# A change to a kernel

A Trainium2 kernel in Tile. Each change is traced through the code before it is run; then its result is given, and at the end why.

## The inputs

From the reference program:

~~~python
D_MODEL = 2048
BATCH = 1
SEQ = 512
DEPTH = 1
CHUNK = 64
EPS = 1e-6
M_HEADS = 4
M_DV = 256
M_DQK = 128
M_WIDTH = M_HEADS * M_DV
M_QK_WIDTH = M_HEADS * M_DQK
C_WIDTH = 1024
C_GROUPS = 8
C_KERNEL = 3
D_FF = 5504
F_KERNEL = 3
SPLIT_SIZES = (M_QK_WIDTH, M_QK_WIDTH, M_WIDTH, M_WIDTH, M_HEADS, M_HEADS,
               C_WIDTH, C_WIDTH, C_WIDTH, D_MODEL, D_MODEL)
IN_WIDTH = sum(SPLIT_SIZES)
F_GATE_OFFSET = 2 * M_QK_WIDTH + 2 * M_WIDTH + M_HEADS
kernel_name = "hybrid_mlstm_shortconv_gated_block"
_drawn_inputs = setup_inputs
def setup_inputs(seed: int = 0) -> dict:
    key = jax.random.key(seed)
    ks = jax.random.split(key, 16)
    f32 = jnp.float32
    nrm = lambda k, shape, scale: (jax.random.normal(k, shape, f32) * scale)
    x = jax.random.normal(ks[0], (BATCH, SEQ, D_MODEL), f32)
    norm_mix_g = 1.0 + nrm(ks[1], (D_MODEL,), 0.02)
    w_in = nrm(ks[2], (D_MODEL, IN_WIDTH), D_MODEL ** -0.5)
    b_in = nrm(ks[3], (IN_WIDTH,), 0.02)
    b_in = b_in.at[F_GATE_OFFSET:F_GATE_OFFSET + M_HEADS].add(jnp.linspace(3.0, 6.0, M_HEADS))
    mlstm_head_g = 1.0 + nrm(ks[4], (M_WIDTH,), 0.02)
    w_branch_m = nrm(ks[5], (M_WIDTH, D_MODEL), M_WIDTH ** -0.5)
    conv_w = nrm(ks[6], (C_KERNEL, C_WIDTH), C_KERNEL ** -0.5)
    w_branch_c = nrm(ks[7], (C_WIDTH, D_MODEL), C_WIDTH ** -0.5)
    w_out = nrm(ks[8], (D_MODEL, D_MODEL), D_MODEL ** -0.5)
    norm_ffn_g = 1.0 + nrm(ks[9], (D_MODEL,), 0.02)
    w_up = nrm(ks[10], (D_MODEL, 2 * D_FF), D_MODEL ** -0.5)
    ffn_conv_w = nrm(ks[11], (F_KERNEL, 2 * D_FF), F_KERNEL ** -0.5)
    ffn_conv_b = nrm(ks[12], (2 * D_FF,), 0.02)
    w_down = nrm(ks[13], (D_FF, D_MODEL), D_FF ** -0.5)
    norm_out_g = 1.0 + nrm(ks[14], (D_MODEL,), 0.02)
    return {"x": x, "norm_mix_g": norm_mix_g, "w_in": w_in, "b_in": b_in,
            "mlstm_head_g": mlstm_head_g, "w_branch_m": w_branch_m, "conv_w": conv_w,
            "w_branch_c": w_branch_c, "w_out": w_out, "norm_ffn_g": norm_ffn_g,
            "w_up": w_up, "ffn_conv_w": ffn_conv_w, "ffn_conv_b": ffn_conv_b,
            "w_down": w_down, "norm_out_g": norm_out_g}
def setup_inputs(seed=0):
    import zlib
    import numpy as np
    out = dict(_drawn_inputs(seed))
    spreads = {}
    factors = {'mlstm_head_g': 8.0, 'norm_ffn_g': 4.155, 'ffn_conv_b': 4.371, 'norm_out_g': 2.786}
    for name, (base, spread) in spreads.items():
        noise = np.random.default_rng([zlib.crc32(name.encode()), seed]).standard_normal(out[name].shape)
        drawn = base * np.exp(spread * noise) if base else spread * noise
        out[name] = __import__('jax').numpy.asarray(drawn.astype(out[name].dtype))
    for name, factor in factors.items():
        out[name] = (out[name] * factor).astype(out[name].dtype)
    return out
~~~

## The kernel

This version passes the check below. Parts that the changes do not touch are left out, as marked.

~~~python
from collections import deque
from contextlib import ExitStack
import concourse.bass as bass
import concourse.tile as tile
from concourse import mybir
from concourse.masks import make_identity
from concourse._compat import with_exitstack
F32 = mybir.dt.float32
F32R = mybir.dt.float32r
AF = mybir.ActivationFunctionType
ALU = mybir.AluOpType
P = 128
T = 512
H2 = T // 2
D = 2048
KD = D // P
HEADS = 4
DV = 256
FF = 5504
NF = FF // P
EPS = 1e-6
QK_SCALE = 128.0 ** -0.5
C_Q, C_K, C_O, C_CB, C_CC, C_CH, C_GM, C_GC = 0, 4, 8, 16, 24, 32, 40, 56
SW = 256
NS = 7
NW = NS * SW
RAW = 6
NC = NW // 2
ACTS = 8
ALONE = ((0, 0), (1, 0))
CHUNKS = [(0, 3), (12, 3), (24, 4)]
K_LAST = 40
PRODUCTS = [(1, 0, 0, 0), (6, 4, 0, 1), (5, 3, 1, 0), (4, 2, 1, 1), (2, 1, 2, 0), (3, 6, 2, 1)]
P1 = (0, 5)
def kpair(c):
    q, r = divmod(c, 2)
    return 4 * q + r, 4 * q + 2 + r
class Item:
    def __init__(self, load, nq, xs, post, pre=None, eight=None):
        self.load, self.nq, self.xs, self.post, self.pre, self.eight = load, nq, xs, post, pre, eight
        self.p1_start, self.urgent, self.done = True, False, False
        self.set = self.num = self.z = self.buf = None
        self.early = False
        self.p1_end = 2 * nq - (3 if eight == nq - 1 else 1)
class Task:
    def __init__(self, load, sums, hi, lo, ready=None):
        self.load, self.sums, self.hi, self.lo, self.ready = load, sums, hi, lo, ready
        self.wh = self.wl = None
        self.raw, self.cost, self.plain, self.after_end, self.pre = None, (0.8, 2.05), False, None, None
        self.done, self.behind, self.lag = False, 2, 4
@with_exitstack
def tile_block(ctx: ExitStack, tc: tile.TileContext, xT, w1, w_v0, w_v1, w_v2, w_bm, w_bc, w_out, w_up, w_down,
               par, b_if, b_v, outT):
    nc = tc.nc
    V, A, G, PE, SP = nc.vector, nc.scalar, nc.gpsimd, nc.tensor, nc.sync
    const = ctx.enter_context(tc.tile_pool(name="const", bufs=1))
    actp = ctx.enter_context(tc.tile_pool(name="act", bufs=ACTS))
    wp = ctx.enter_context(tc.tile_pool(name="w", bufs=3))
    psum = ctx.enter_context(tc.tile_pool(name="ps", bufs=1, space=bass.MemoryType.PSUM))
    dram = ctx.enter_context(tc.tile_pool(name="dram", bufs=1, space=bass.MemoryType.DRAM))
    ctx.enter_context(tc.manual_schedule())
    uid = [0]
    def nm(s):
        uid[0] += 1
        return f"{s}_{uid[0]}"
    def f(ap):
        return ap.bitcast(F32)
    def C(shape, dt, s):
        return const.tile(shape, dt, tag=s, name=s)
    def slots(t):
        return t.rearrange("p (s n) -> p s n", n=SW)
    def two(ap):
        return ap.unsqueeze(1).to_broadcast([P, 2, ap.shape[-1]])
# ... lines 74 to 81 left out
    def col(base, j): return pcol[:, base + j:base + j + 1]
    def g_mix(j): return col(0, j)
    def g_ffn(j): return col(16, j)
    def g_out(j): return col(32, j)
    def g_head(j): return col(48, j)
    def cw_neg(tap, j): return pneg[:, 8 * tap + j:8 * tap + j + 1]
    def bias(blk): return col(80, blk)
    def fwc(which, j): return col(152 + 2 * NF * which, j)
    def fw_neg(which, j): return pneg[:, 24 + NF * which + j:24 + NF * which + j + 1]
    bank = [psum.tile([P, T], F32, tag=f"bank{i}", name=f"bank{i}") for i in range(8)]
    P_BANK, SIDE = bank[3], bank[7]
    SETS = (bank[0:3], bank[4:7])
# ... lines 94 to 96 left out
    def D_(shape, s):
        return dram.tile(shape, F32, name=s)
# ... lines 99 to 105 left out
    def noop():
        pass
    def store(dst, src, key=None):
        def fn():
            A.dma_start(dst, src)
            stored.add(key)
        late.append(fn)
    def add_to(dst, src, key):
        def fn():
            G.dma_start(dst, src, accum_op=ALU.add)
            stored.add(key)
        late.append(fn)
    def pair_ap(d, a, b):
        return d[a:b + 1:b - a].rearrange("j p t -> p j t")
    def sb_pair(t):
        return t[:, :2 * T].rearrange("p (j t) -> p j t", j=2)
    def eight_task(it, q):
        t = Task(None, None, None, None)
        t.wh, t.wl = [None, None], [None, None]
        def load():
            t.raw = wp.tile([P, NW], F32, tag="raw", name=nm("raw"), bufs=RAW)
            it.load(t.raw, q, True)
        def blk(b, r):
            return t.raw[:, :4 * SW].rearrange("p (b s r n) -> p b s r n", b=2, s=2, r=2)[:, b, :, r]
        def at(w, b):
            return w[:, b * SW:(b + 1) * SW].rearrange("p (s n) -> p s n", n=P)
        def hi(r):
            w = t.wh[r] = wp.tile([P, NC], F32R, tag="wh", name=nm("wh"), bufs=4)
            A.activation(at(w, 0), blk(0, r), AF.Copy)
            A.activation(at(w, 1), blk(1, r), AF.Copy, scale=-1.0)
        def lo(r):
            w = t.wl[r] = wp.tile([P, NC], F32R, tag="wl", name=nm("wl"), bufs=3)
            V.tensor_sub(at(w, 0), blk(0, r), at(f(t.wh[r]), 0))
            V.scalar_tensor_tensor(at(w, 1), blk(1, r), -1.0, at(f(t.wh[r]), 1), op0=ALU.mult, op1=ALU.subtract)
            if r:
                t.raw = None
        t.load, t.sums, t.hi, t.lo = load, [], hi, lo
        t.cost = (0, 1.5)
        return t
    def weight_task(it, q):
        if q == it.eight:
            return eight_task(it, q)
        t = Task(None, None, None, None)
        t.wh, t.wl = [None, None], [None, None]
        def load():
            t.raw = wp.tile([P, NW], F32, tag="raw", name=nm("raw"), bufs=RAW)
            it.load(t.raw, q, (it.num, q) in ALONE)
        def s13():
            x = slots(t.raw)
            V.tensor_add(x[:, 4:6], x[:, 0:4:3], two(x[:, 2]))
        def s2():
            x = slots(t.raw)
            V.tensor_add(x[:, 6], x[:, 5], x[:, 0])
        def s4():
            x = slots(t.raw)
            V.tensor_add(x[:, 2], x[:, 6], x[:, 1])
        def half(r):
            return slots(t.raw)[:, :, r * P:(r + 1) * P]
        def seven(w):
            return w.rearrange("p (s n) -> p s n", n=P)
        def hi(r):
            t.wh[r] = wp.tile([P, NC], F32R, tag="wh", name=nm("wh"), bufs=4)
            A.activation(seven(t.wh[r]), half(r), AF.Copy)
        def lo(r):
            t.wl[r] = wp.tile([P, NC], F32R, tag="wl", name=nm("wl"), bufs=3)
            V.tensor_sub(seven(t.wl[r]), half(r), seven(f(t.wh[r])))
            if r:
                t.raw = None
        t.load, t.sums, t.hi, t.lo = load, [s2, s4], hi, lo
        if (it.num, q) in ALONE:
            t.sums = [s13, s2, s4]
        return t
    def fill(raw, srcs):
        def at(i):
            return raw[:, i * SW:(i + 1) * SW].rearrange("p (k n) -> p k n", n=P)
        a11, a12, a21, a22 = srcs
        SP.dma_start(at(4), a11)
        SP.dma_start(at(5), a22)
        for i in (4, 5):
            G.dma_start(at(i), a21, accum_op=ALU.add)
    def tiles_load(w, n1, n2, k0=0):
        def load(raw, q, bare=False):
            if not bare:
                fill(raw, [w[n, :, k0 + 4 * q + i:k0 + 4 * q + i + 2, :] for n in (n1, n2) for i in (0, 2)])
            src = w[n1:n2 + 1:n2 - n1, :, k0 + 4 * q:k0 + 4 * q + 4, :]
            SP.dma_start(raw[:, :4 * SW].rearrange("p (b m) -> p b m", b=2), src.rearrange("b p k n -> p b (k n)"))
        return load
    def rows_load(w, c0):
        def load(raw, q, bare=False):
            fill(raw, [w[:, 4 * q + i:4 * q + i + 2, c0 + b * P:c0 + (b + 1) * P] for b in range(2) for i in (0, 2)])
            for b in range(2):
                SP.dma_start(raw[:, 2 * b * SW:2 * (b + 1) * SW].rearrange("p (k n) -> p k n", n=P),
                             w[:, 4 * q:4 * q + 4, c0 + b * P:c0 + (b + 1) * P])
        return load
    def cell_mm(it, q, r, t):
        c = 2 * q + r
        x = it.xs[c]
        first, last = c == 0, c == 2 * it.nq - 1
        def three(ps, ws, xs, start, stop=last):
            h, l = (w[r][:, ws * P:(ws + 1) * P] for w in (t.wh, t.wl))
            xh, xl = (x[:, b + xs * SW:b + xs * SW + SW] for b in (0, NW))
            PE.matmul(ps, h, xh, start=start, stop=False, skip_group_check=True)
            PE.matmul(ps, h, xl, start=False, stop=False, skip_group_check=True)
            PE.matmul(ps, l, xh, start=False, stop=stop, skip_group_check=True)
        if q == it.eight:
            assert not first
            for k in range(2):
                for ws, xs, b, half in ((k, 2 * k, 0, 0), (k, 2 * k + 1, 2, 0), (2 + k, 2 * k + 1, 1, 1), (2 + k, 4 + k, 2, 1)):
                    three(SETS[it.set][b][:, half * H2:(half + 1) * H2], ws, xs, False, last and k == 1)
            t.wh[r] = t.wl[r] = None
            return
        def p1():
            three(P_BANK[:, it.set * H2:(it.set + 1) * H2], *P1, first and it.p1_start, c == it.p1_end)
        if last:
            p1()
        for ws, xs, b, half in PRODUCTS:
            three(SETS[it.set][b][:, half * H2:(half + 1) * H2], ws, xs, first and half == 0)
        if not last:
            p1()
        t.wh[r] = t.wl[r] = None
    def evac_first(it):
        A.activation(it.z[:, SW:2 * SW], P_BANK[:, it.set * H2:(it.set + 1) * H2], AF.Copy)
    def evac_ops(it):
        z = slots(it.z)
        b0, b1, b2 = (slots(b) for b in SETS[it.set])
        return [lambda: V.tensor_add(z[:, 0:4:3], b0, two(z[:, 1])),
                lambda: V.tensor_add(z[:, 1:3], b1, two(z[:, 3])),
                lambda: V.tensor_add(z[:, 3], b1[:, 0], z[:, 2]),
                lambda: V.tensor_add(z[:, 1:3], b2, z[:, 1:3])]
    def cell_task(xs, c, d, scale=None, key=None, eight=False):
        k1, k2 = kpair(c) if isinstance(c, int) else c
        t = Task(None, None, None, None)
        def new_raw():
            t.raw = wp.tile([P, NW], F32, tag="raw", name=nm("xraw"), bufs=RAW)
        def load():
            new_raw()
            for dst, k in zip(t.two(), (k1, k2)):
                SP.dma_start(dst, d[k])
        def two_k():
            return (t.raw[:, :T], t.raw[:, T:2 * T]) if eight else (t.raw[:, 5 * SW:], t.raw[:, :2 * SW])
        def scaled():
            for ap, k in zip(two_k(), (k1, k2)):
                A.activation(ap, ap, AF.Copy, scale=scale(k))
        def diff():
            x = slots(t.raw)
            V.tensor_sub(x[:, 4:6], x[:, 0:4:2], x[:, 1:4:2])
        def t3():
            x = slots(t.raw)
            V.tensor_sub(x[:, 2:4], x[:, 1:6:4], two(x[:, 6]))
        def e():
            x = slots(t.raw)
            V.scalar_tensor_tensor(x[:, 4], x[:, 3], -1.0, x[:, 1], op0=ALU.mult, op1=ALU.subtract)
        def t4():
            x = slots(t.raw)
            V.scalar_tensor_tensor(x[:, 6], x[:, 4], -1.0, x[:, 0], op0=ALU.mult, op1=ALU.subtract)
        def hi():
            t.act = actp.tile([P, 2 * NW], F32R, tag="act", name=nm("act"))
            A.activation(t.act[:, :m], t.raw[:, :m], AF.Copy)
        def lo():
            V.tensor_sub(t.act[:, NW:NW + m], t.raw[:, :m], f(t.act[:, :m]))
            t.raw = None
            xs[t.cell] = t.act
            t.act = None
        t.load, t.sums, t.hi, t.lo, t.new_raw = load, [diff] if eight else [t3, e, t4], hi, lo, new_raw
        t.two, m = two_k, 6 * SW if eight else NW
        if scale:
            t.pre, t.behind = scaled, 1
        t.cost = (0.65, 1.7) if eight else (1.35, 1.95)
        t.ready = (lambda: all(k in stored for k in key)) if key else None
        return t
    def direct_cell(xs, c, it, d=None, scale=None, key=None, eight=False):
        t = cell_task(xs, c, d, None, key, eight)
        cell_t3, cell_load = t.sums[0], t.load
        k1, k2 = kpair(c)
        def load():
            if d is not None:
                cell_load()
            else:
                t.new_raw()
        def t3():
            assert it.done
            a, b = t.two()
            V.tensor_add(a, a, it.z[:, :T])
            V.tensor_sub(b, b, it.z[:, T:])
            it.z_read = True
            cell_t3()
        def scaled():
            assert it.done
            for ap, z, k in zip(t.two(), (it.z[:, :T], it.z[:, T:]), (k1, k2)):
                A.activation(ap, z, AF.Copy, scale=scale(k))
            it.z_read = True
        it.z_read = False
        t.load = load
        if d is not None:
            t.sums = [t3] + t.sums[1:]
        else:
            t.pre, t.behind = scaled, 3
        t.cost = (t.cost[0] + (1.35 if d is not None else 0), t.cost[1])
        t.after_end = it
        return t
    small = {}
    def sm(s, n=4):
        if s not in small:
            small[s] = C([P, n], F32, s)
        return small[s]
    def rsqrt_a(src, scale, eps, n):
        v, y = sm("nv")[:, :n], sm("ny")[:, :n]
        if isinstance(eps, float):
            V.tensor_scalar(v, src, scale, eps, op0=ALU.mult, op1=ALU.add)
        else:
            V.scalar_tensor_tensor(v, src, scale, eps, op0=ALU.mult, op1=ALU.add)
        A.activation(y, v, AF.Sqrt)
    def rsqrt_b(dst, n):
        v, y, t = sm("nv")[:, :n], sm("ny")[:, :n], sm("nt")[:, :n]
        V.reciprocal(y, y)
        V.tensor_mul(t, y, y)
        V.tensor_mul(t, t, v)
        V.tensor_scalar(t, t, -0.5, 1.5, op0=ALU.mult, op1=ALU.add)
        V.tensor_mul(dst, y, t)
    rs1 = sm("rs1")
    def sum_tokens(ps, sq, n, nt, first, last):
        for b in range(n):
            for t in range(nt):
                o = (b * nt + t) * P
                PE.matmul(ps[:, t:t + 1], sq[:, o:o + P], ones[:, 0:1], start=first and b + t == 0,
                          stop=last and b == n - 1, skip_group_check=True)
    def rows_stages(ps, dst, diag, nt=4):
        def cols_a():
            rsqrt_a(ps[:, :nt], 1.0 / D, EPS, nt)
        def cols_b():
            rsqrt_b(rs1[:, :nt], nt)
            for t in range(nt):
                V.tensor_scalar(diag[:, t * P:(t + 1) * P], ident, rs1[:, t:t + 1], None, op0=ALU.mult)
        def rows_pe():
            PE.matmul(SIDE[:, :nt * P], ones, diag[:, :nt * P], start=True, stop=True)
        def rows_post():
            A.activation(dst[:, :nt * P], SIDE[:, :nt * P], AF.Copy)
        return cols_a, cols_b, rows_pe, rows_post
    combos = [(cs, ct) for cs in range(4) for ct in range(cs, 4)]
    ccol, ecol = C([P, 12, 4], F32, "ccol"), C([P, 4, 4], F32, "ecol")
    GATE, GATE1 = SETS[1][2], SETS[1][1][:, :H2]
    gb = [mA[:, :T], mA[:, T:2 * T], mB[:, :T], mB[:, T:2 * T], mC, z2[:, :T], z2[:, T:]]
    gst = mC[:, :KD * 8].rearrange("p (k n) -> p k n", n=8)
    gates = {}
    def gate_weights():
        held[0] = 1
        gwt = wp.tile([P, NW], F32R, tag="raw", name="gw", bufs=RAW)
        gw = gates["w"] = gwt[:, :640].rearrange("p (i n) -> p i n", n=160)
        G.memset(f(gwt[:, :640]), 0.0)
        for h in range(HEADS):
            src = gst.rearrange("p k (z h) -> p h k z", h=4)[:, h]
            hi, lo, nh, nl = (gw[:, i, 32 * h:32 * h + 32].rearrange("p (k z) -> p k z", z=2) for i in range(4))
            A.activation(hi, src, AF.Copy)
            V.tensor_sub(lo, src, f(hi))
            A.activation(nh, f(hi), AF.Copy, scale=-1.0)
            A.activation(nl, f(lo), AF.Copy, scale=-1.0)
    def gate_mm(c, x):
        k1, k2 = kpair(c)
        first, last = c == 0, c == KD // 2 - 1
        def st(i, k):
            return gates["w"][:, i, 2 * k:2 * k + P]
        def xs(s, n, b):
            return x[:, b + s * SW:b + (s + n) * SW]
        for n, (i, b) in enumerate(((0, 0), (0, NW), (1, 0))):
            PE.matmul(GATE, st(i, k2), xs(0, 2, b), start=first and n == 0, stop=False, skip_group_check=True)
        for n, (i, b) in enumerate(((0, 0), (0, NW), (1, 0))):
            PE.matmul(GATE1, st(i, k1), xs(5, 1, b), start=first and n == 0, stop=last and n == 2, skip_group_check=True)
            PE.matmul(GATE[:, H2:], st(i + 2, k1), xs(3, 1, b), start=False, stop=last and n == 2,
                      skip_group_check=True)
    def gate_stages():
        g = gb[4]
        def shift_pe():
            PE.matmul(SIDE, identw[:, 1:P + 1], g, start=True, stop=True)
        def chain_a():
            pi, pf = gb[0], gb[1]
            keep, ar = gb[5], gb[6]
            G.memset(keep, 1.0)
            G.memset(keep[:, 0:T:P], 0.0)
            G.memset(ar, 0.0)
            V.tensor_scalar(pi, g, bic, None, op0=ALU.add)
            V.tensor_scalar(pf, SIDE, bfc, None, op0=ALU.add)
            e = gb[2]
            A.activation(e, pf, AF.Abs)
            A.activation(e, e, AF.Exp, scale=-1.0)
        def chain_b():
            e, u, l = gb[2], gb[3], gb[4]
            V.tensor_scalar(u, e, 1.0, None, op0=ALU.add)
            A.activation(l, u, AF.Ln)
        def chain_c():
            pf, e, u, l, lf = gb[1], gb[2], gb[3], gb[4], gb[2]
            V.scalar_tensor_tensor(u, u, -1.0, e, op0=ALU.add, op1=ALU.subtract)
            V.tensor_sub(l, l, u)
            V.scalar_tensor_tensor(lf, pf, 0.0, l, op0=ALU.min, op1=ALU.subtract)
        def chain2():
            pi, lf, b, keep, ar = gb[0], gb[2], gb[1], gb[5], gb[6]
            V.tensor_tensor_scan(b, keep, lf, 0.0, op0=ALU.mult, op1=ALU.add)
            cr0, M = gb[2], gb[0]
            V.tensor_sub(cr0, pi, b)
            V.tensor_copy(ar[:, P:T:P], b[:, P - 1:T - P:P])
            V.tensor_tensor_scan(M, ar, cr0, 0.0, op0=ALU.add, op1=ALU.max)
            store(gates_d, M, "gates")
            en = gb[3]
            V.tensor_add(en, b, M)
            A.activation(en, en, AF.Exp, scale=-1.0)
        def chain3():
            cr, b = [gb[2], gb[4], gb[5], gb[6]], gb[1]
            for d in range(1, 4):
                for cs in range(4 - d):
                    a = b[:, (cs + d) * P - 1:(cs + d) * P]
                    s = slice(cs * P, (cs + 1) * P)
                    V.tensor_scalar(cr[d][:, s], cr[d - 1][:, s], a, None, op0=ALU.add)
        def heads(n):
            return SIDE[:, :n * P].rearrange("p (n h e) -> p n h e", h=4, e=32)[:, :, :, 0]
        def cols(g0):
            def pe():
                cr = [gb[2], gb[4], gb[5], gb[6]]
                for n, (cs, ct) in enumerate(combos[g0:g0 + 4]):
                    PE.transpose(SIDE[:, n * P:(n + 1) * P], cr[ct - cs][:, cs * P:(cs + 1) * P], ident)
            def post():
                n = len(combos[g0:g0 + 4])
                V.tensor_copy(ccol[:, g0:g0 + n, :], heads(n))
            return pe, post
        def en_pe():
            for ct in range(4):
                PE.transpose(SIDE[:, ct * P:(ct + 1) * P], gb[3][:, ct * P:(ct + 1) * P], ident)
        def en_post():
            V.tensor_copy(ecol, heads(4))
        return [(shift_pe, chain_a), (noop, chain_b), (noop, chain_c), (noop, chain2), (noop, chain3), (noop, noop),
                cols(0), cols(4), cols(8), (en_pe, en_post)]
    def cbias(cs, ct, h):
        n = combos.index((cs, ct))
        return ccol[:, n, h:h + 1]
    def head_stages(h):
        qk, S, vn = mB, mA, mB
        q, k = qk[:, :T], qk[:, T:2 * T]
        So = {0: 0, 1: 512, 2: 896, 3: 1152}
        ssq, den, ff = sm("ssq"), sm("den"), sm("ff")
        def load():
            SP.dma_start(S[:, :T], gates_d[32 * h:32 * h + 1, :].to_broadcast([P, T]))
            SP.dma_start(qk[:, :2 * T], qk_d[h])
            SP.dma_start(z2, v_d[h])
        def b_pe(cs):
            def fn():
                w = T - cs * P
                PE.matmul(SIDE[:, :w], k[:, cs * P:(cs + 1) * P], q[:, cs * P:], start=True, stop=True)
            return fn
        def b_post(cs):
            def fn():
                w = T - cs * P
                p = S[:, So[cs]:So[cs] + w]
                for ct in range(cs, 4):
                    o = (ct - cs) * P
                    A.activation(p[:, o:o + P], S[:, ct * P:(ct + 1) * P], AF.Exp, bias=cbias(cs, ct, h), scale=-1.0)
                G.affine_select(out=p[:, :P], in_=p[:, :P], pattern=[[1, P]], compare_op=ALU.is_ge,
                                fill=0.0, base=0, channel_multiplier=-1)
            return fn
        def b_post2(cs):
            def fn():
                w = T - cs * P
                p = S[:, So[cs]:So[cs] + w]
                V.scalar_tensor_tensor(p, SIDE[:, :w], QK_SCALE, p, op0=ALU.mult, op1=ALU.mult)
            return fn
        def v_pe(g):
            def fn():
                for n in range(4):
                    tb, b = 2 * g + n // 2, n % 2
                    PE.transpose(SIDE[:, n * P:(n + 1) * P], z2[:, b * T + tb * P:b * T + (tb + 1) * P], ident)
            return fn
        def v_post(g):
            def fn():
                if g == 0:
                    G.memset(vn.rearrange("p (c n) -> p c n", n=258)[:, :, 256:], 1.0)
                for c in range(2):
                    o = (2 * g + c) * 258
                    A.activation(vn[:, o:o + DV], SIDE[:, c * DV:(c + 1) * DV], AF.Copy)
            return fn
        def c_pe(ct):
            def fn():
                for cs in range(ct + 1):
                    o = So[cs] + (ct - cs) * P
                    PE.matmul(SIDE[:, :258], S[:, o:o + P], vn[:, cs * 258:(cs + 1) * 258], start=cs == 0, stop=cs == ct)
            return fn
        def c_post(ct):
            def fn():
                c = slice(ct, ct + 1)
                A.activation(den[:, c], SIDE[:, DV:DV + 1], AF.Abs)
                hn = z2[:, ct * DV:(ct + 1) * DV]
                A.activation(hn, SIDE[:, :DV], AF.Square, accum_out=ssq[:, c])
                V.tensor_max(den[:, c], den[:, c], ecol[:, c, h])
                V.tensor_mul(den[:, c], den[:, c], den[:, c])
                V.tensor_scalar(den[:, c], den[:, c], EPS, None, op0=ALU.mult)
                rsqrt_a(ssq[:, c], 1.0 / DV, den[:, c], 1)
            return fn
        def c_post2(ct):
            def fn():
                c = slice(ct, ct + 1)
                hn = z2[:, ct * DV:(ct + 1) * DV]
                rsqrt_b(ff[:, c], 1)
                A.activation(hn, SIDE[:, :DV], AF.Copy, scale=ff[:, c])
                if ct == 3:
                    SP.dma_start(sb_pair(vn), pair_ap(so_d, 2 * h, 2 * h + 1))
            return fn
        def t_pe(b):
            def fn():
                for ct in range(4):
                    PE.transpose(SIDE[:, ct * P:(ct + 1) * P], z2[:, ct * DV + b * P:ct * DV + (b + 1) * P], ident)
            return fn
        def t_post(b):
            def fn():
                t = vn[:, b * T:(b + 1) * T]
                V.scalar_tensor_tensor(t, SIDE, g_head(2 * h + b), t, op0=ALU.mult, op1=ALU.mult)
                store(hm_d[2 * h + b], t, ("hm", 2 * h + b))
            return fn
        gap = (noop, noop)
        out = [gap, (noop, load), gap, gap]
        for cs in (3, 2, 1, 0):
            out += [(b_pe(cs), b_post(cs)), (noop, b_post2(cs))]
        out += [(v_pe(g), v_post(g)) for g in range(2)] + [gap]
        for ct in range(4):
            out += [(c_pe(ct), c_post(ct)), (noop, c_post2(ct)), gap]
        return out + [(t_pe(b), t_post(b)) for b in range(2)]
    def normed(it):
        V.tensor_mul(sb_pair(it.z), sb_pair(it.z), two(rstd))
    def halves(it):
        return it.z[:, :T], it.z[:, T:]
    def qk_post(h):
        def post(it):
            a, b = halves(it)
            def fn():
                A.activation(a, a, AF.Identity, bias=bias(C_Q + h))
                A.activation(b, b, AF.Identity, bias=bias(C_K + h), scale=-1.0)
                store(qk_d[h], it.z, ("qk", h))
            return [(1.2, lambda: normed(it)), (0, fn)]
        return post
    def v_post(h):
        def post(it):
            a, b = halves(it)
            def fn():
                A.activation(a, a, AF.Identity, bias=bvc[:, 2 * h:2 * h + 1])
                A.activation(b, b, AF.Identity, bias=bvc[:, 2 * h + 1:2 * h + 2], scale=-1.0)
                store(v_d[h], it.z, ("v", h))
            return [(1.2, lambda: normed(it)), (0, fn)]
        return post
    def sig_post(d, c, j1, j2, key):
        def post(it):
            a, b = halves(it)
            def fn():
                A.activation(a, a, AF.Sigmoid, bias=bias(c + j1))
                A.activation(b, b, AF.Sigmoid, bias=bias(c + j2), scale=-1.0)
                store(pair_ap(d, j1, j2), sb_pair(it.z), (key, j1))
            return [(1.2, lambda: normed(it)), (0, fn)]
        return post
    def conv_post(j):
        def post(it):
            a, b = halves(it)
            def one():
                A.activation(a, a, AF.Identity, bias=bias(C_CC + j))
            def two_():
                V.scalar_tensor_tensor(b, b, bias(C_CH + j), a, op0=ALU.subtract, op1=ALU.mult)
                A.activation(a, b, AF.Copy, scale=cw_neg(2, j))
            def three():
                V.scalar_tensor_tensor(a[:, 1:], b[:, :T - 1], cw_neg(1, j), a[:, 1:], op0=ALU.mult, op1=ALU.add)
                V.scalar_tensor_tensor(a[:, 2:], b[:, :T - 2], cw_neg(0, j), a[:, 2:], op0=ALU.mult, op1=ALU.add)
                V.tensor_mul(a, a, mC)
                store(yc_d[j], a, ("yc", j))
            return [(1.2, lambda: normed(it)), (0, one), (0.7, two_), (2.1, three)]
        return post
    def conv_pre(j):
        def pre(it):
            flush(it.num - 1)
            SP.dma_start(mC, cb_d[j])
        return pre
    bufs = (mA, mB)
    def load_pair(d, j1, j2):
        def pre(it):
            it.buf = bufs[it.num % 2]
            SP.dma_start(sb_pair(it.buf), pair_ap(d, j1, j2))
        return pre
    def cb_post(p):
        def post(it):
            j1, j2 = kpair(p)
            a, b = halves(it)
            def fn():
                A.activation(a, a, AF.Identity, bias=bias(C_CB + j1))
                A.activation(b, b, AF.Identity, bias=bias(C_CB + j2), scale=-1.0)
                store(pair_ap(cb_d, j1, j2), sb_pair(it.z), ("cb", p))
            return [(1.2, lambda: normed(it)), (0, fn)]
        return post
    def yc_post(p):
        def post(it):
            j1, j2 = kpair(p)
            def fn():
                b = it.z[:, T:]
                V.tensor_mul(it.z, it.z, it.buf[:, :2 * T])
                A.activation(b, b, AF.Copy, scale=-1.0)
                store(pair_ap(mc_d, j1, j2), sb_pair(it.z), ("mc", p))
            return [(1.2, fn)]
        return post
    def ym_post(p):
        def post(it):
            j1, j2 = kpair(p)
            def fn():
                V.tensor_mul(it.z, it.z, it.buf[:, :2 * T])
                if p < 6:
                    b = it.z[:, T:]
                    A.activation(b, b, AF.Copy, scale=-1.0)
                    add_to(pair_ap(mc_d, j1, j2), sb_pair(it.z), ("m", p))
                it.done = True
            return [(1.2, fn)]
        return post
    def residual(it):
        a, b = halves(it)
        V.tensor_add(a, it.buf[:, :T], a)
        V.tensor_sub(b, it.buf[:, T:2 * T], b)
    acc, normal = (mC, rstd), {}
    def out_post(p):
        def post(it):
            j1, j2 = kpair(p)
            def one():
                residual(it)
                store(pair_ap(h_d, j1, j2), sb_pair(it.z), ("h", p))
                it.done = True
            def square():
                if p:
                    A.activation(it.buf[:, :2 * T], it.z, AF.Square)
                    for i in range(2):
                        late.append(lambda i=i: G.dma_start(acc[i], it.buf[:, i * T:(i + 1) * T], accum_op=ALU.add))
                else:
                    for i, x in enumerate(halves(it)):
# ... lines 635 to 637 left out
                    def rows_post_up():
                        rows_post()
                        normal["up"] = True
                    def sums():
                        sum_tokens(SIDE, mC, 1, 4, True, False)
                        sum_tokens(SIDE, rstd, 1, 4, False, True)
# ... lines 644 to 651 left out
    def up_post(j):
        def post(it):
# ... lines 654 to 656 left out
            def norm():
                assert normal["up"]
                normed(it)
            def one():
                A.activation(y0, a, AF.Identity, scale=fwc(2, j), bias=fwc(3, j))
                A.activation(y1, b, AF.Identity, scale=fw_neg(2, j), bias=fwc(3, NF + j))
            def two_():
                V.scalar_tensor_tensor(y0[:, 1:], a[:, :T - 1], fwc(1, j), y0[:, 1:], op0=ALU.mult, op1=ALU.add)
                V.scalar_tensor_tensor(y0[:, 2:], a[:, :T - 2], fwc(0, j), y0[:, 2:], op0=ALU.mult, op1=ALU.add)
            def three():
                V.scalar_tensor_tensor(y1[:, 1:], b[:, :T - 1], fw_neg(1, j), y1[:, 1:], op0=ALU.mult, op1=ALU.add)
                V.scalar_tensor_tensor(y1[:, 2:], b[:, :T - 2], fw_neg(0, j), y1[:, 2:], op0=ALU.mult, op1=ALU.add)
            def silu():
                A.activation(y0, y0, AF.Silu)
            def four():
                V.tensor_mul(y0, y0, y1)
                store(a_d[j], y0, ("a", j))
            return [(1.2, norm), (0, one), (1.4, two_), (1.4, lambda: (silu(), three())), (0.7, four)]
        return post
    def down_post(c, p):
        def post(it):
            j1, j2 = kpair(p)
            def fn():
                b = it.z[:, T:]
                A.activation(b, b, AF.Copy, scale=-1.0)
                add_to(pair_ap(h_d, j1, j2), sb_pair(it.z), ("d", c, p))
            return [(0.1, fn)]
        return post
    steps, items_all, all_cells = [], [], []
    DOWN = 40 + 16 + 8 + NF
    rot = [(z2, zs[1], zs[0])[(n - 40) % 3] for n in range(DOWN - 3, DOWN)]
    DOWN_Z = rot + [b[:, :2 * T] for b in ((mA, mB) if DOWN % 2 else (mB, mA))]
    def add(items, inter):
        i = 0
        while i < len(items):
# ... lines 692 to 708 left out
    def phase(items, xs, cells, spread=(-4, -2, -1, 0, 2, 3, 5, 6)):
        inter = {0, len(items) - 2}
        e = len(steps)
        add(items, inter)
        for n, t in enumerate(cells):
            t.cell, t.xs, t.spread, t.after = n, xs, e + spread[n], 0
            if t.after_end:
                t.after_end.urgent = True
                t.after = [i for i in range(e) if steps[i][0] is t.after_end][-1] + t.lag
            use = [s for s in range(e, len(steps)) if steps[s][1] == n // 2]
            t.first, t.last = use[0], use[-1]
            all_cells.append(t)
    X = {}
# ... lines 722 to 734 left out
    MLSTM_AT = 4 * 9 + 2
    START = 8
    GATES_AT = 20
# ... lines 738 to 748 left out
        def load():
            if c < 5:
                SP.dma_start(buf[:, :T], xT[k1])
                SP.dma_start(buf[:, T:2 * T], xT[k2])
            else:
                cell_load()
        def square(srcs):
            assert c < 5 or c - 5 not in sqs
            sqs[c] = buf
            for i, src in enumerate(srcs):
                w = src.shape[-1]
                A.activation(buf[:, i * w:(i + 1) * w], src, AF.Square)
        def scaled():
            if c < 5:
                t.new_raw()
                srcs = buf[:, :T], buf[:, T:2 * T]
            else:
                srcs = t.two()
                square(srcs)
            for ap, src, k in zip(t.two(), srcs, (k1, k2)):
                A.activation(ap, src, AF.Copy, scale=g_mix(k))
        cell_hi = t.hi
        def hi():
            cell_hi()
            if c < 5:
                squares.append(lambda: square([buf[:, :2 * T]]))
# ... lines 775 to 777 left out
    YC, HM, MM, HH = {}, {}, {}, {}
# ... lines 779 to 784 left out
    def m_cell(c):
        if c > 5:
            return direct_cell(MM, c, ym_items[c], mc_d, None, [("mc", c)], True)
        t = cell_task(MM, c, mc_d, None, [("m", c)])
        t.after_end, t.lag = ym_items[c], 7
        return t
# ... lines 791 to 793 left out
    def up_load(j):
        return tiles_load(w_up, j, NF + j)
# ... lines 796 to 798 left out
    for c, (k0, nq) in enumerate(CHUNKS):
        AA = {}
# ... lines 801 to 808 left out
    NL = NF - K_LAST
    class Last:
        def __init__(self, n):
            self.half, self.p = divmod(n, 8)
            self.n = n
    lasts = [Last(n) for n in range(16)]
    plain = {}
    def last_weight(n):
        t = Task(None, None, None, None)
        m = 2 * NL * P
        def load():
            n1, n2 = kpair(n % 8)
            t.raw = wp.tile([P, NW], F32, tag="raw", name=nm("raw"), bufs=RAW)
            src = w_down[n1:n2 + 1:n2 - n1, :, K_LAST:, :]
            SP.dma_start(t.raw[:, :m].rearrange("p (b m) -> p b m", b=2), src.rearrange("b p k n -> p b (k n)"))
        def hi():
            t.wh = wp.tile([P, NC], F32R, tag="wh", name=nm("wh"), bufs=4)
            A.activation(t.wh[:, :m], t.raw[:, :m], AF.Copy)
        def lo():
            t.wl = wp.tile([P, NC], F32R, tag="wl", name=nm("wl"), bufs=3)
            V.tensor_sub(t.wl[:, :m], t.raw[:, :m], f(t.wh[:, :m]))
            t.raw = None
# ... lines 831 to 833 left out
    def last_act():
        t = Task(None, None, None, None)
        m = NL * T
        def load():
            t.raw = wp.tile([P, NW], F32, tag="raw", name=nm("xraw"), bufs=RAW)
            for i in range(NL):
                SP.dma_start(t.raw[:, i * T:(i + 1) * T], a_d[K_LAST + i])
        def hi():
            t.act = actp.tile([P, 2 * NW], F32R, tag="act", name=nm("act"))
            A.activation(t.act[:, :m], t.raw[:, :m], AF.Copy)
        def lo():
            V.tensor_sub(t.act[:, m:2 * m], t.raw[:, :m], f(t.act[:, :m]))
            t.raw = None
            plain["x"] = t.act
            t.act = None
# ... lines 849 to 854 left out
    t.cell, t.first, t.last, t.after, t.spread, t.xs = "x", e_last, e_last + 15, 0, e_last - 4, plain
# ... lines 856 to 879 left out
    def load_next():
        i = n_load[0]
        while n_lo[0] < i and order[n_lo[0]].done:
            n_lo[0] += 1
        if i == len(order) or i - n_lo[0] + held[0] == RAW or (order[i].ready and not order[i].ready()):
            return False
        order[i].load()
        n_load[0] += 1
        return True
    def loads():
        while load_next():
            pass
    def load_to(t):
        while t in order[n_load[0]:]:
            assert load_next()
    def lo_ops(t):
        def done():
            t.done = True
        if isinstance(t.wh, list):
            return [lambda: t.lo(0), lambda: (t.lo(1), done())]
        return [lambda: (t.lo(), done())]
    def weave(*lists):
        lists = [deque(x) for x in lists]
        while any(lists):
            for x in lists:
                if x:
                    x.popleft()()
    def flush_late():
        while late:
            late.pop(0)()
    def flush(upto):
        if posts and posts[0][0] <= upto:
            while posts and posts[0][0] <= upto:
                for _, fn in posts.popleft()[1]:
                    fn()
            flush_late()
    hf_tiles = {}
    def hf(n):
        i = n // 7
        if i not in hf_tiles:
            hf_tiles[i] = actp.tile([P, 2 * NW], F32, tag="act", name=nm("hf"))
        return hf_tiles[i][:, n % 7 * T:(n % 7 + 1) * T]
    def hf_load(n):
        if n < 16:
            half, p = divmod(n, 8)
            assert ("d", 2, p) in stored
            j1, j2 = kpair(p)
            SP.dma_start(hf(n).rearrange("p (j t) -> p j t", j=2),
                         h_d[j1:j2 + 1:j2 - j1, :, half * H2:(half + 1) * H2].rearrange("j p t -> p j t"))
    LBANKS = (bank[0], bank[1], bank[2], bank[4])
    LCOLS = (bank[5], bank[6])
    lbufs = [DOWN_Z[(len(items_all) - DOWN + n) % 5] for n in (3, 0, 1, 2)]
    def last_mm(l, t):
        ps = LBANKS[l.n % 4]
        x = plain["x"]
        for b in range(2):
            out = ps[:, b * H2:(b + 1) * H2]
            for k in range(NL):
                o = (b * NL + k) * P
                h, lw = t.wh[:, o:o + P], t.wl[:, o:o + P]
                xh, xl = (x[:, m + k * T + l.half * H2:m + k * T + (l.half + 1) * H2] for m in (0, NL * T))
                PE.matmul(out, h, xh, start=b + k == 0, stop=False, skip_group_check=True)
                PE.matmul(out, h, xl, start=False, stop=False, skip_group_check=True)
                PE.matmul(out, lw, xh, start=False, stop=k == NL - 1, skip_group_check=True)
    acc0 = mC
    def last_post(l):
        h = hf(l.n)
        V.tensor_add(h, LBANKS[l.n % 4], h)
        sq = lbufs[l.n % 4][:, :T] if l.n else acc0
        A.activation(sq, h, AF.Square)
    def last_acc(l):
        if l.n:
            V.tensor_add(acc0, acc0, lbufs[l.n % 4][:, :T])
    def last_sum(l):
        if not l.half:
            if l.p == 7:
                sum_tokens(LCOLS[0], acc0, 2, 2, True, True)
            return
        sum_tokens(LCOLS[l.half], lbufs[l.n % 4], 2, 2, l.p == 0, l.p == 7)
    def last_scale(half, p, row):
        h = hf(8 * half + p)
        for b, j in enumerate(kpair(p)):
            s = h[:, b * H2:(b + 1) * H2]
            V.scalar_tensor_tensor(s, s, g_out(j), row, op0=ALU.mult, op1=ALU.mult)
        j1, j2 = kpair(p)
        A.dma_start(outT[j1:j2 + 1:j2 - j1, :, half * H2:(half + 1) * H2].rearrange("j p t -> p j t"),
                     h.rearrange("p (j t) -> p j t", j=2))
    warm = actp.tile([P, T], F32R, tag="act", name="warm")
# ... lines 968 to 982 left out
    def small_loads():
        G.dma_start(pcol[:, 16:], par[:, 16:])
        G.dma_start(bvc, b_v.rearrange("o (b p) -> p (o b)", p=P), allow_slow_non_contiguous=True)
        for h in range(HEADS):
            G.dma_start(bic[32 * h:32 * h + 1], b_if[:, h:h + 1])
            G.dma_start(bfc[32 * h:32 * h + 1], b_if[:, 4 + h:5 + h])
    def negated():
        V.tensor_scalar(pneg[:, :24], pcol[:, 56:80], -1.0, None, op0=ALU.mult)
        for i in range(3):
            a = 152 + 2 * NF * i + NF
            V.tensor_scalar(pneg[:, 24 + NF * i:24 + NF * (i + 1)], pcol[:, a:a + NF], -1.0, None, op0=ALU.mult)
    def start_pre(t):
        load_to(t)
        if t.pre:
            t.pre()
            t.pre = None
    def start_sums(t, ahead=None):
        start_pre(t)
        for fn in t.sums:
            fn()
        if ahead:
            start_pre(ahead)
        if isinstance(t.wh, list):
            t.hi(0)
            t.hi(1)
        else:
            t.hi()
# ... lines 1010 to 1047 left out
    def gate_step(s):
        if s == START:
            gate_weights()
        elif s < START + 4:
            for c in range(3 * (s - START - 1), min(8, 3 * (s - START))):
                gate_mm(c, X[c])
            if s == START + 3:
                A.activation(gb[4], GATE, AF.Copy, scale=mrow)
                g = gb[4].rearrange("p (j t) -> p j t", j=2)
                V.scalar_tensor_tensor(g, two(GATE1), mrow, g, op0=ALU.mult, op1=ALU.add)
                held[0] = 0
                gates.clear()
                def scaled():
                    V.tensor_mul(gb[4], gb[4], rstd)
                    negated()
# ... lines 1063 to 1068 left out
    def due(num):
        n = num + 2
        return ends.get(n if n < len(items_all) and (n < 42 or items_all[n].pre) else n + 1, len(steps))
# ... lines 1072 to 1216 left out
    def tiles(w):
        kt, nb = w.shape[0] // P, w.shape[1] // P
        return w.reshape(kt, P, nb, P).transpose(2, 1, 0, 3)
    def cols(v):
        return v.reshape(-1, P).T
# ... lines 1222 to 1225 left out
    def rows(*ws):
        w = np.concatenate(ws, axis=1)
        return w.reshape(KD, P, -1).transpose(1, 0, 2)
# ... lines 1229 to 1243 left out
def kernel(**inputs):
# ... lines 1245 to 1251 left out
    for name, a in _layout({k: _np.asarray(v) for k, v in inputs.items()}).items():
        a = _np.ascontiguousarray(a)
        arrays[f"in_{name}_dram"] = a
        args.append(nc.dram_tensor(f"in_{name}_dram", a.shape, _mybir.dt.from_np(a.dtype), kind="ExternalInput").ap())
    args.append(nc.dram_tensor("out_0_dram", (KD, P, T), F32, kind="ExternalOutput").ap())
# ... lines 1257 to 1261 left out
~~~

## The check

Each version is built for the chip and then run in the instruction-level simulator with its race detector on. The run must end, and the outputs must be finite and agree with the reference within bounds. A version can fail by a data race, a semaphore race, a deadlock, NaN or inf, wrong values, a read of memory that it has not written, or a refusal by the build. The simulator fills memory that was never written with NaN and refuses most reads of bytes that still belong to an earlier tile. Tile gives a tile its slot at its first write; tiles of one tag take their slots in the order in which the code first writes them, while other ready work may be reordered; a deadlock over slots is found when the kernel is built.

## Change 1, to the kernel above

~~~diff
--- before.py
+++ after.py
@@ -314,14 +314,12 @@
             V.tensor_scalar(v, src, scale, eps, op0=ALU.mult, op1=ALU.add)
         else:
             V.scalar_tensor_tensor(v, src, scale, eps, op0=ALU.mult, op1=ALU.add)
-        A.activation(y, v, AF.Sqrt)
+        G.tensor_scalar(y, v, 0.0, -0.5, op0=ALU.add, op1=ALU.pow)
     def rsqrt_b(dst, n):
         v, y, t = sm("nv")[:, :n], sm("ny")[:, :n], sm("nt")[:, :n]
-        V.reciprocal(y, y)
-        V.tensor_mul(t, y, y)
-        V.tensor_mul(t, t, v)
-        V.tensor_scalar(t, t, -0.5, 1.5, op0=ALU.mult, op1=ALU.add)
-        V.tensor_mul(dst, y, t)
+        V.scalar_tensor_tensor(t, v, -0.5, y, op0=ALU.mult, op1=ALU.mult)
+        V.tensor_mul(t, t, y)
+        V.scalar_tensor_tensor(dst, t, 1.5, y, op0=ALU.add, op1=ALU.mult)
     rs1 = sm("rs1")
     def sum_tokens(ps, sq, n, nt, first, last):
         for b in range(n):
~~~

### Trace

1. The diff has two hunks inside two neighbouring helpers.
   - In `rsqrt_a`, `A.activation(y, v, AF.Sqrt)` becomes `G.tensor_scalar(y, v, 0.0, -0.5, op0=ALU.add, op1=ALU.pow)`. It reads `nv[:, :n]` and writes `ny[:, :n]`, both [128, n] fp32 in SBUF with n of 1 or up to 4.
   - In `rsqrt_b`, five VectorE instructions become three, over `nv`, `ny`, `nt` and `dst`. No pool tag, bank or shape changes.

2. Arithmetic of the new `rsqrt_a`. Before, y = sqrt(v). Now y = (v + 0.0)^-0.5, so y already approximates 1/sqrt(v), and the dropped `V.reciprocal(y, y)` is consistent with that.

3. Arithmetic of the new `rsqrt_b`. Old form: t = y², t = t·v, t = -0.5t + 1.5, dst = y·t. New form: `V.scalar_tensor_tensor(t, v, -0.5, y, ...mult, mult)` gives t = -0.5·v·y. `V.tensor_mul(t, t, y)` gives -0.5·v·y². The last line gives (t + 1.5)·y. This is the same Newton step. With v = 4 and y = 0.5: t = -1, then -0.5, then 1.0·0.5 = 0.5, which is correct.

4. Does any intermediate become NaN or inf? The power needs v > 0. In `cols_a`, v = sum/2048 + 1e-6, where the sum is of squares, so v > 0. In `c_post`, v = ssq/256 + EPS·den², with `den` the maximum of an absolute value and `ecol`, the transpose of exp(-(b+M)). The exponential is positive unless it underflows, and the old sqrt followed by a reciprocal would have diverged at zero as well. Rows of `ones` give every partition a sum, so no lane holds a stray zero.

5. Who writes `nv` before the first read? `V.tensor_scalar(v, src, ...)` or `V.scalar_tensor_tensor(v, src, scale, eps, ...)` writes the same [:, :n] slice on VectorE. The new GpSimd instruction then reads it, and `rsqrt_b` reads `ny`, which that instruction wrote. `nt` is written by the first new line before the second reads it. No name is new, and every slice uses the same n.

6. Can GpSimd reach its operands? Its one tensor input is `nv` and its output `ny`, both from `C`, a `const` SBUF pool. The PSUM sources, `ps[:, :nt]` in `cols_a`, are still consumed by VectorE. The PSUM rule on GpSimd is therefore untouched, and immediates 0.0 and -0.5 need no memory.

7. Is `pow` accepted on that engine as the second operation of `tensor_scalar`? The Trainium skill does not say which ALU operations GpSimd supports. It describes GpSimd elementwise work as slower code on its cores, not as forbidden. The add-then-pow pair stays within one fp32 arithmetic family, with no mixing of bitwise operations. Here the residual build risk remains open.

8. Ordering under `tc.manual_schedule()`. V writes `nv`, G reads it, G writes `ny`, V reads it. Previously the middle engine was A. The printed code has no hand-written wait or increment around the pair, and other cross-engine pairs in it, such as `G.affine_select` after `A.activation` and before V's `p` multiply, are ordered by access tracking. Removing A takes no explicit wait with it.

9. Reuse across calls: `c_post(0)` and then `c_post(1)` both write `nv`. The second write follows the first G read and the V read in `rsqrt_b`; the tracked write-after-read on both G and V covers it. `c_post2` runs before the next `c_post` in the `out` list, with `ny` consumed by then. On G, consecutive Pool instructions reading partitions another core wrote need a wait; here V's tracked accesses to `nv` and `ny` stand between the G instructions.

10. Can a G queue cycle appear? G's queue also holds accumulate DMAs from `fill` and `add_to`. The new instruction waits for V's `nv`, and V's `nv` waits for `sum_tokens` matmuls or SumSq on A. Earlier G DMAs wait on loads, computed results or stores issued earlier in program order. The new instruction's own waits, for `nv` and `ny`, point to an earlier program position, so a cycle through it is unlikely. `gate_weights` and `G.memset` follow the same order. Slots: `small` tiles are in a bufs=1 pool with their own tags, so nothing is added.

11. Accuracy: one Newton step squares the relative error of y, so a pow good to 1e-4 leaves about 1e-8, below fp32 rounding. The activation table switch to Sqrt vanishes, which alters only time.

12. Weighing: the riskiest new access is G reading `nv` and V reading `ny`, closed by the tracked dependency on those tiles. The open point is the legality of `pow` on GpSimd. The forecast is a pass, with a build refusal as the main alternative.

Verdict before the run: it passes the check (chance of passing: 84 in 100).

### Result

The version was refused by the build.

~~~text
AssertionError: tensor_scalar on nc.gpsimd: op0=add and op1=pow must each be one of bypass, add, subtract, mult, max, min, is_equal, is_gt, is_ge, is_le, is_lt, the Pool engine's TENSOR_SCALAR op set (neuron-cc: NCC_IXCG966 "Instruction engine check failed (Pool)"; a bit-vector op pair is a Vector-engine-only form there, NCC_IBIR766). not_equal and the bit-vector ops run on nc.vector.tensor_scalar; divide, pow, mod and abs_max on neither engine's tensor_scalar
  line 1256, in kernel: tile_block(tc, *args)
  line 1119, in tile_block: fn()
  line 332, in cols_a: rsqrt_a(ps[:, :nt], 1.0 / D, EPS, nt)
  line 317, in rsqrt_a: G.tensor_scalar(y, v, 0.0, -0.5, op0=ALU.add, op1=ALU.pow)
~~~

## Trying a fix

The build refuses `op1=ALU.pow` of the `G.tensor_scalar` at line 317. Line 332 in `cols_a` is only its first caller; lines 1119 and 1256 lead there. Step 7 left this legality open. The message admits `add` on the Pool engine but not `pow`, and says neither engine's tensor_scalar takes `pow`, so moving the line to `V` fails too. The rewritten `rsqrt_b` is sound but needs y near v^-0.5; restoring the `Sqrt` alone would hand it v^0.5. A repair has to supply v^-0.5. Since v is positive, exp(-0.5 ln v) does so with `AF.Ln` and `AF.Exp`, both already used in `gate_stages`. No other printed line uses `pow`, and `c_post` reaches the same helper.

~~~diff
--- before.py
+++ after.py
@@ -315,5 +315,6 @@
         else:
             V.scalar_tensor_tensor(v, src, scale, eps, op0=ALU.mult, op1=ALU.add)
-        G.tensor_scalar(y, v, 0.0, -0.5, op0=ALU.add, op1=ALU.pow)
+        A.activation(y, v, AF.Ln)
+        A.activation(y, y, AF.Exp, scale=-0.5)
     def rsqrt_b(dst, n):
         v, y, t = sm("nv")[:, :n], sm("ny")[:, :n], sm("nt")[:, :n]
~~~

Both functions are already built in this kernel, and the tracked order is V's `nv`, the two ScalarE writes of `ny`, then V's reads. For v = 4 the pair gives 0.5, as the new Newton step expects. An error in the logarithm becomes half that relative error in y and is squared by the step. The remaining risks are an inaccurate table result for very small v in `c_post` and tight output bounds; both look small. No slot is added. Chance of passing: 91 in 100.

The patched version passed the check.

The run confirms that the build takes `AF.Ln` then `AF.Exp` and that the values stay within bounds; the patched version was not run on a chip. The patch cures the fault and keeps the three-line `rsqrt_b`. It gives up the move from ScalarE to GpSimd and spends two activations where the original had one. The code shows another mend, which was not run: `AF.Sqrt` followed by `V.reciprocal(y, y)` before the same three lines.

## Why change 1 failed

An operation code is legal only if the engine's form of the instruction has it, whatever the operands, shapes and memory. Here the rule comes from the build's message, which lists the set of the Pool engine's form. Before the change these lines asked for no power at all: ScalarE took the square root, VectorE the reciprocal, and a Newton step refined the quotient.

On a chip. The build refuses this version, so no program exists and nothing reaches a chip.

The trace in hindsight. Step 7 went wrong. It asked the right question, then offered "The add-then-pow pair stays within one fp32 arithmetic family" as support. That was an assumption: the builder checks each operation against a list. Step 12 then left the open point as an alternative to a pass.

The code printed before the change gave a caution, not proof. No printed `G` call computes with a two-operation scalar form; they are `memset`, `affine_select` and DMAs. No line printed there uses `ALU.pow` either.

Step 1 counts two hunks; the diff has one, which spans both helpers. In step 4, "Rows of `ones` give every partition a sum" is loose: in `sum_tokens`, `ones[:, 0:1]` is the moving column, and each output partition is one token's sum. The algebra in step 3 holds, and the patched version relies on it.

To carry over. When a change moves arithmetic to another engine or brings in a new operation, check each operation against the list that the engine accepts for that instruction. `pow` is refused on GpSimd's `tensor_scalar` and, by the message, on VectorE's too.
